# Feed-forward, convolution and sparse-attention step for prompt and sample tokens

A Trainium2 kernel in Tile, and a series of changes to it. Each change is traced through the code, then its result is given.

The kernel carries 256 prompt and 32 sample tokens through feed-forward blocks, a gated convolution, a sparse-attention block and a final norm. `Weights` loads weight chunks by DMA into the `raw` ring, and `convert` splits each unit into `whi` and `wlo` on Scalar and Vector a few units before TensorE multiplies it. `cmp_side` is a generator that gathers and compresses cache rows; `tick` advances it between products at the rate `FILL`. In the feed-forward and convolution parts PSUM is divided into four `mm`, two `tr` and two `acc` banks. Tile supplies the semaphores and gives each tile a slot at its first write, while `tc.manual_schedule()` leaves the issue order to the code.

## The inputs

The reference program's inputs, by name, type and shape:

~~~text
x_prompt: float32 [1, 256, 1024]
x_sample: float32 [8, 4, 1024]
state_conv: float32 [1, 8, 2, 1024]
cache_cmp_kv: float32 [1, 160, 128, 2, 4, 64]
cache_sel_kv: float32 [1, 160, 128, 2, 4, 64]
cache_win_kv: float32 [1, 8, 512, 2, 4, 64]
page_table: int32 [8, 16]
norm_ffa: float32 [2, 1024]
w_ffa_gu: float32 [2, 1024, 5632]
w_ffa_down: float32 [2, 2816, 1024]
norm_mix: float32 [2, 1024]
norm_ffb: float32 [2, 1024]
w_ffb_gu: float32 [2, 1024, 5632]
w_ffb_down: float32 [2, 2816, 1024]
w_conv_in: float32 [1, 1024, 3072]
w_conv: float32 [1, 3, 1024]
w_conv_out: float32 [1, 1024, 1024]
w_nsa_in: float32 [1, 1024, 2608]
pe_cmp: float32 [1, 32, 64]
w_cmp_k1: float32 [1, 32, 64, 64]
w_cmp_k2: float32 [1, 64, 64]
w_cmp_v1: float32 [1, 32, 64, 64]
w_cmp_v2: float32 [1, 64, 64]
w_nsa_out: float32 [1, 1024, 1024]
norm_final: float32 [1024]
~~~

## The kernel

This version passes the check below. Parts that the changes do not touch are left out, as marked.

~~~python
from contextlib import ExitStack, contextmanager
import concourse.bass as bass
import concourse.tile as tile
from concourse import mybir
from concourse._compat import with_exitstack
F32 = mybir.dt.float32
F32R = mybir.dt.float32r
I32 = mybir.dt.int32
AF = mybir.ActivationFunctionType
OP = mybir.AluOpType
AX = mybir.AxisListType
PSUM = bass.MemoryType.PSUM
P = 128
D = 1024
KD = D // P
FF = 2816
NF = FF // P
NP = 256
NB = 8
NT = 4
NS = NB * NT
N = NP + NS
KV = 4
HD = 64
PAGE = 128
NPG = 16
FILL = 0.235
EPS = 1e-6
NEG = -1e30
SCALE = HD ** -0.5
N_IN = 2608
UE = NP + 2 + NB * (NT + 2)
RAW, SPLIT, PAGES = 5, 4, 3
V_FFA, V_PE, V_MIX, V_FFB, V_FIN, V_CONV = 0, 16, 32, 48, 64, 72
class Weights:
    AHEAD = 2
    def __init__(self, nc, raw, split, bufs):
        self.nc, self.raw, self.split, self.bufs = nc, raw, split, bufs
        self.chunks, self.units = [], []
        self.loaded = self.done = self.used = 0
        self.live = 0
        self.left = {}
        self.tiles, self.parts = {}, {}
        self.stop = None
    def chunk(self, loads, nk, cols):
        self.chunks.append((loads, nk, cols))
        return len(self.chunks) - 1
    def unit(self, c, view):
        self.units.append((c, view))
        self.left[c] = self.left.get(c, 0) + 1
    def load_ahead(self, most=99):
        end = len(self.chunks) if self.stop is None else self.stop
        while self.loaded < end and self.live < min(self.bufs, most):
            loads, nk, cols = self.chunks[self.loaded]
            t = self.raw.tile([P, 2048], F32, name="raw")
            v = t[:, :nk * cols].rearrange("p (k c) -> p k c", c=cols)
            for put, src in loads:
                self.nc.sync.dma_start(put(v), src)
            self.tiles[self.loaded] = v
            self.loaded += 1
            self.live += 1
    def convert(self):
        c, view = self.units[self.done]
        v = view(self.tiles[c])
        hi, lo = [self.split.tile([P, 1024], F32R, name=n) for n in ("whi", "wlo")]
        n = 1
# ... lines 67 to 69 left out
        for t in (hi, lo):
# ... lines 71 to 75 left out
            parts.append(t)
        self.nc.scalar.activation(parts[0], v, AF.Copy)
        self.nc.vector.tensor_sub(parts[1], v, parts[0])
        nk = v.shape[1]
# ... lines 80 to 82 left out
        if not self.left[c]:
            del self.tiles[c]
            self.live -= 1
            self.load_ahead()
    def ahead(self):
        self.load_ahead()
        while self.done < len(self.units) and self.done <= self.used + self.AHEAD:
            if self.units[self.done][0] not in self.tiles:
                break
            self.convert()
    def next(self):
        self.ahead()
        r = self.parts.pop(self.used)
        self.used += 1
        return r
@with_exitstack
def tile_step(ctx, tc, x_prompt, x_sample, state_conv, cache_cmp, cache_sel, cache_win, page_table,
# ... lines 100 to 104 left out
    const = ctx.enter_context(tc.tile_pool(name="const", bufs=1))
    raw = ctx.enter_context(tc.tile_pool(name="raw", bufs=RAW))
    split = ctx.enter_context(tc.tile_pool(name="split", bufs=SPLIT))
    tmp = ctx.enter_context(tc.tile_pool(name="tmp", bufs=1))
    ctx.enter_context(tc.manual_schedule())
    banks = {}
    @contextmanager
    def psum_banks(**counts):
        with tc.tile_pool(name="psum", bufs=2, space=PSUM) as pool:
            banks.update(pool=pool, **counts)
            yield
    def bank(name):
        return banks["pool"].tile([P, 512], F32, name=name, bufs=banks[name])
    def mmb():
        return bank("mm")
    def trb():
        return bank("tr")
    def accb():
        return bank("acc")
    def mm(out, lhsT, rhs, start, stop):
        nc.tensor.matmul(out, lhsT, rhs, start=start, stop=stop, skip_group_check=True)
    mid = ctx.enter_context(tc.tile_pool(name="mid", bufs=1))
    vec = const.tile([96, P], F32, name="vec")
    xnat = raw.tile([P, 2048], F32, name="raw")
    xv = xnat.rearrange("p (a d) -> p a d", a=2)
    xsn = raw.tile([P, 2048], F32, name="raw")
    st_in = raw.tile([P, 2048], F32, name="raw")[:16, :D]
    ptb = const.tile([P, P], I32, name="ptb")
    W2 = const.tile([P, HD], F32, name="W2")
    def load_vec(queue, off, ap):
        n = ap.shape[0] * KD
        queue.dma_start(vec[off:off + n, :], ap.rearrange("l (k p) -> (l k) p", p=P))
    load_vec(nc.scalar, V_FFA, norm_ffa)
    nc.sync.dma_start(xv, x_prompt.rearrange("b (a p) d -> p (b a) d", p=P))
    nc.scalar.dma_start(xsn[:NS, :D], x_sample.rearrange("b t d -> (b t) d"))
    def load_rest():
        q = nc.gpsimd
        for off, ap in ((V_MIX, norm_mix), (V_FFB, norm_ffb), (V_CONV, w_conv[0])):
            load_vec(q, off, ap)
        q.dma_start(vec[V_FIN:V_FIN + KD, :], norm_final.rearrange("(k p) -> k p", p=P))
        q.dma_start(vec[V_PE:V_PE + 16, :], pe_cmp[0].rearrange("(a b) d -> a (b d)", b=2))
        q.dma_start(st_in, state_conv[0].rearrange("b w d -> (b w) d"))
        q.dma_start(ptb, bass.AP(tensor=page_table.tensor, offset=page_table.offset, ap=[[0, P], [1, P]]))
    jp = const.tile([P, P], I32, name="jp")
    nc.gpsimd.iota(jp, pattern=[[1, P]], base=0, channel_multiplier=-1)
    ident = const.tile([P, P], F32, name="ident")
    nc.vector.tensor_scalar(ident, jp, 0.0, None, op0=OP.is_equal)
    ones = const.tile([P, P], F32, name="ones")
    nc.vector.memset(ones, 1.0)
    eps = const.tile([P, 1], F32, name="eps")
    nc.vector.memset(eps, EPS)
    def tr(out, in_):
        k = in_.shape[0]
        nc.tensor.transpose(out, in_, ident[:k, :k])
    W = Weights(nc, raw, split, RAW - 1)
    def cols_of(w2d, cols, w=256):
        v = w2d.rearrange("(k p) c -> p k c", p=P)
        return [(lambda t: t, v[:, :, cols:cols + w])]
    def half(h):
        return lambda v: v[:, :, h * P:(h + 1) * P]
    def plan_ffn(gu, down, first=False):
        for f0, f1 in HALVES:
            cuts = list(range(f0, f1, 2)) + [f1]
            if first and not f0:
                cuts = [f0] + list(range(f0 + 1, f1, 2)) + [f1]
            for f, e in zip(cuts, cuts[1:]):
                g = W.chunk(cols_of(gu, f * P, (e - f) * P), KD, (e - f) * P)
# ... lines 172 to 183 left out
    HALVES = ((0, 12), (12, 22))
    def plan_conv():
        for d in range(0, KD, 2):
            for part in (1, 2, 0):
                c = W.chunk(cols_of(w_conv_in[0], part * D + d * P), KD, 256)
                for h in range(2):
                    W.unit(c, half(h))
        for d in range(0, KD, 2):
            c = W.chunk(cols_of(w_conv_out[0], d * P), KD, 256)
            for h in range(2):
                W.unit(c, half(h))
    plan_ffn(w_ffa_gu[0], w_ffa_down[0], first=True)
    plan_conv()
    plan_ffn(w_ffb_gu[0], w_ffb_down[0])
# ... lines 198 to 229 left out
    xT = const.tile([P, KD, N], F32, name="xT")
    xh = const.tile([P, KD, N], F32R, name="xh")
    xl = const.tile([P, KD, N], F32R, name="xl")
    ss = const.tile([P, N], F32, name="ss")
    vecT = const.tile([P, 96], F32, name="vecT")
    sT = const.tile([P, KD, 16], F32, name="sT")
    def vectors(r0, r1):
        pv = trb()
        tr(pv[:, :r1], vec[:r1])
        nc.vector.tensor_copy(vecT[:, r0:r1], pv[:, r0:r1])
    def states():
        ps = trb()
        for d in range(KD):
            tr(ps[:, d * 16:(d + 1) * 16], st_in[:, d * P:(d + 1) * P])
        nc.vector.tensor_copy(sT, ps[:, :KD * 16].rearrange("p (d s) -> p d s", d=KD))
    def gated_hi(d, v):
        nc.scalar.activation(xh[:, d], xT[:, d], AF.Copy, scale=vecT[:, v + d:v + d + 1])
    def gated_lo(d, v):
        nc.vector.scalar_tensor_tensor(xl[:, d], xT[:, d], vecT[:, v + d:v + d + 1], xh[:, d], op0=OP.mult, op1=OP.subtract)
    def squares(d):
        sq = tmp.tile([P, N], F32, name="sq", bufs=2)
        nc.scalar.activation(sq, xT[:, d], AF.Square)
        if d == 0:
            nc.gpsimd.tensor_copy(ss, sq)
        else:
            nc.gpsimd.tensor_add(ss, ss, sq)
    def gated(d, v):
        gated_hi(d, v)
        gated_lo(d, v)
        squares(d)
    def token_factor():
        p = accb()
        mm(p[:, :N], ones, ss, True, True)
        r = tmp.tile([P, N], F32, name="rms")
        nc.scalar.activation(r, p[:, :N], AF.Sqrt, scale=1.0 / D, bias=eps)
        rB = tmp.tile([P, N], F32, name="rB")
        nc.vector.reciprocal(rB, r)
        return rB
    def product(p, ah, al, k0, nk, start, stop):
        hi, lo = W.next()
        o = p[:hi.shape[2], :N]
        for k in range(nk):
            s, e = start and k == 0, stop and k == nk - 1
            mm(o, hi[:, k], ah[:, k0 + k], s, False)
            mm(o, hi[:, k], al[:, k0 + k], False, False)
            mm(o, lo[:, k], ah[:, k0 + k], False, e)
    def products2(p0, p1, ah, al, late=2, between=None):
        u = [W.next(), W.next()]
        for ks in (range(KD - late), range(KD - late, KD)):
            for p, (hi, lo) in zip((p0, p1), u):
                for k in ks:
                    mm(p[:, :N], hi[:, k], ah[:, k], k == 0, False)
                    mm(p[:, :N], hi[:, k], al[:, k], False, False)
                    mm(p[:, :N], lo[:, k], ah[:, k], False, k == KD - 1)
            if ks[0] == 0 and between:
                between()
    waiting = []
    def later(n, f):
        waiting.append([n, f])
    def tick(cost):
        due = [w for w in waiting if w[0] <= 1]
        waiting[:] = [w for w in waiting if w[0] > 1]
        for w in waiting:
            w[0] -= 1
        for _, f in due:
            f()
        fill.step(cost)
    def flush():
        while waiting:
            tick(0)
    class Fill:
        def __init__(self):
            self.gen, self.owed, self.rate = None, 0.0, 0.0
        def step(self, cost):
            self.owed += cost * self.rate
            while self.gen is not None and self.owed > 0:
                try:
                    self.owed -= next(self.gen)
                except StopIteration:
                    self.gen = None
        def drain(self):
            self.owed = 1e9
            self.step(0)
    fill = Fill()
    def pair(work, name, n):
        return (work.tile([P, n, N], F32R, name=name + "h", bufs=1), work.tile([P, n, N], F32R, name=name + "l", bufs=1))
    def ffn(work, after):
        Ah, Al = pair(work, "A", 12)
        rB = None
        for f0, f1 in HALVES:
            nf = f1 - f0
            for f in range(nf):
                pg, pu = mmb(), mmb()
                if f0 == 0 and f == 0:
                    products2(pg, pu, xh, xl)
                    rB = token_factor()
                else:
                    product(pg, xh, xl, 0, KD, True, True)
                    tick(3.0)
                    product(pu, xh, xl, 0, KD, True, True)
                tick(3.0)
                t1 = work.tile([P, N], F32, name="t1")
                nc.vector.tensor_mul(t1, pg[:, :N], rB)
                s1 = work.tile([P, N], F32, name="s1")
                nc.scalar.activation(s1, t1, AF.Silu)
                t2 = work.tile([P, N], F32, name="t2")
                nc.vector.tensor_mul(t2, pu[:, :N], rB)
                a = work.tile([P, N], F32, name="a")
                nc.gpsimd.tensor_mul(a, s1, t2)
                def rest(f=f, a=a):
                    nc.scalar.activation(Ah[:, f], a, AF.Copy)
                    nc.vector.tensor_sub(Al[:, f], a, Ah[:, f])
                later(1, rest)
            m = nf // 2
            for d in range(KD):
                py = mmb()
                product(py, Ah, Al, 0, m, True, False)
                tick(2.2)
                product(py, Ah, Al, m, m, False, True)
                nc.vector.scalar_tensor_tensor(xT[:, d], py[:, :N], 0.5, xT[:, d], op0=OP.mult, op1=OP.add)
                if f1 == NF:
                    after(d)
                tick(2.2)
    def conv_mixer(work, v_next):
        Ah, Al = pair(work, "A", 12)
        ust = work.tile([P, KD, 18], F32, name="ust", bufs=1)
        rB = None
        vals = {}
        def state(d):
            ue = work.tile([P, UE], F32, name="ue")
            us = ue[:, NP + 2:].rearrange("p (b w) -> p b w", w=NT + 2)
            cg, v = vals[1, d], vals[2, d]
            nc.vector.memset(ue[:, 0:2], 0.0)
            nc.vector.tensor_copy(us[:, :, 0:2], sT[:, d].rearrange("p (b w) -> p b w", w=2))
            nc.gpsimd.tensor_mul(ue[:, 2:NP + 2], cg[:, :NP], v[:, :NP])
            nc.gpsimd.tensor_mul(us[:, :, 2:], cg[:, NP:].rearrange("p (b t) -> p b t", t=NT),
                                 v[:, NP:].rearrange("p (b t) -> p b t", t=NT))
            later(1, lambda: taps(d, ue, us))
        def taps(d, ue, us):
            nc.vector.tensor_copy(ust[:, d, 0:2], ue[:, NP:NP + 2])
            nc.vector.tensor_copy(ust[:, d, 2:].rearrange("p (b w) -> p b w", w=2), us[:, :, NT:])
            wc = [vecT[:, V_CONV + i * KD + d:V_CONV + i * KD + d + 1] for i in range(3)]
            c = work.tile([P, UE], F32, name="cv")
            n = UE - 2
            nc.scalar.activation(c[:, :n], ue[:, :n], AF.Copy, scale=wc[0])
            nc.vector.scalar_tensor_tensor(c[:, :n], ue[:, 1:n + 1], wc[1], c[:, :n], op0=OP.mult, op1=OP.add)
            nc.vector.scalar_tensor_tensor(c[:, :n], ue[:, 2:n + 2], wc[2], c[:, :n], op0=OP.mult, op1=OP.add)
            vals["c", d] = c
        def gate(d):
            bg, c = vals[0, d], vals["c", d]
            a = work.tile([P, N], F32, name="a")
            nc.gpsimd.tensor_mul(a[:, :NP], bg[:, :NP], c[:, :NP])
            nc.gpsimd.tensor_mul(a[:, NP:].rearrange("p (b t) -> p b t", t=NT),
                                 bg[:, NP:].rearrange("p (b t) -> p b t", t=NT),
                                 c[:, NP + 2:].rearrange("p (b w) -> p b w", w=NT + 2)[:, :, :NT])
            later(1, lambda: parts(d, a))
        def parts(d, a):
            nc.scalar.activation(Ah[:, d], a, AF.Copy)
            nc.vector.tensor_sub(Al[:, d], a, Ah[:, d])
        for d0 in range(0, KD, 2):
            for part in (1, 2, 0):
                ps = {d: mmb() for d in (d0, d0 + 1)}
                if d0 == 0 and part == 1:
                    products2(ps[0], ps[1], xh, xl)
                    rB = token_factor()
                for d, p in ps.items():
                    if not (d0 == 0 and part == 1):
                        product(p, xh, xl, 0, KD, True, True)
                    t = work.tile([P, N], F32, name=("t1", "t2", "s1")[part])
                    nc.vector.tensor_mul(t, p[:, :N], rB)
# ... lines 400 to 405 left out
        p0, p1 = mmb(), mmb()
        tick(0)
        products2(p0, p1, Ah, Al, late=2, between=flush)
        for d in range(KD):
            if d < 2:
                p = (p0, p1)[d]
            else:
                p = mmb()
                product(p, Ah, Al, 0, KD, True, True)
            nc.vector.tensor_add(xT[:, d], p[:, :N], xT[:, d])
            gated(d, v_next)
            tick(3.0)
        so = raw.tile([P, 2048], F32, name="raw")[:18, :D]
        for hb in range(2):
            ps = trb()
            for i in range(4):
                tr(ps[:18, i * P:(i + 1) * P], ust[:, hb * 4 + i])
            nc.scalar.activation(so[:, hb * 512:(hb + 1) * 512], ps[:18], AF.Copy)
        nc.scalar.dma_start(conv_p[0, 0], so[0:2])
        nc.scalar.dma_start(conv_s[0].rearrange("b w d -> (b w) d"), so[2:18])
    fin = {}
    def last(work, d):
        y = work.tile([P, N], F32, name="t1")
        nc.scalar.activation(y, xT[:, d], AF.Copy, scale=vecT[:, V_FIN + d:V_FIN + d + 1])
        squares(d)
        h, i = divmod(d, 4)
        if i == 0:
            fin[h] = [trb(), trb(), accb()]
        for a in range(3):
            tr(fin[h][a][:min(P, N - a * P), i * P:(i + 1) * P], y[:, a * P:min(N, (a + 1) * P)])
        if d == 0:
            fin["y"] = [work.tile([P, a, D], F32, name=f"y{a}", bufs=1) for a in (2, 1)]
        if d == 3:
            Y, Z = fin["y"]
            nc.scalar.activation(Y[:, 0, :512], fin[0][0], AF.Copy)
            nc.vector.tensor_copy(Y[:, 1, :512], fin[0][1])
            nc.vector.tensor_copy(Z[:NS, 0, :512], fin[0][2][:NS])
    def final_out(work):
        Y, Z = fin["y"]
        p = accb()
        for a in range(3):
            m = min(P, N - a * P)
            mm(p[:m, a:a + 1], ss[:, a * P:a * P + m], ones[:, 0:1], True, True)
        r = tmp.tile([P, 4], F32, name="rn")
        for rows, cs in ((slice(0, P), slice(0, 2)), (slice(0, NS), slice(2, 3))):
            nc.scalar.activation(r[rows, cs], p[rows, cs], AF.Sqrt, scale=1.0 / D, bias=eps[rows])
            nc.vector.reciprocal(r[rows, cs], r[rows, cs])
        nc.scalar.activation(Y[:, 0, 512:], fin[1][0], AF.Copy, scale=r[:, 0:1])
        nc.vector.tensor_scalar(Y[:, 0, :512], Y[:, 0, :512], r[:, 0:1], None, op0=OP.mult)
        yv = y_prompt[0].rearrange("(a p) d -> p a d", p=P)
        nc.sync.dma_start(yv[:, 0], Y[:, 0])
        nc.vector.tensor_scalar(Y[:, 1, 512:], fin[1][1], r[:, 1:2], None, op0=OP.mult)
        nc.scalar.activation(Y[:, 1, :512], Y[:, 1, :512], AF.Copy, scale=r[:, 1:2])
        nc.sync.dma_start(yv[:, 1], Y[:, 1])
        nc.scalar.activation(Z[:NS, 0, 512:], fin[1][2][:NS], AF.Copy, scale=r[:NS, 2:3])
        nc.vector.tensor_scalar(Z[:NS, 0, :512], Z[:NS, 0, :512], r[:NS, 2:3], None, op0=OP.mult)
        nc.scalar.dma_start(y_sample.rearrange("b t d -> (b t) d"), Z[:NS, 0])
    KcT = mid.tile([P, 2, NB, 64], F32, name="KcT")
    Vc = mid.tile([P, NB, KV * HD], F32, name="Vc")
    b1 = const.tile([P, 1], F32, name="b1")
    idxc = const.tile([P, 64], I32, name="idxc")
    idxs = const.tile([P, 32], I32, name="idxs")
    rows_c = cache_cmp[0].rearrange("n (q l) c k d -> (n q) (l c k d)", l=2)
    rows_s = cache_sel[0].rearrange("n (q l) c k d -> (n q) (l c k d)", l=4)
    GELU = AF.Gelu_apprx_tanh
    def indices():
        pi = const.tile([P, 1], I32, name="pi")
        nc.gpsimd.iota(pi, pattern=[[0, 1]], base=0, channel_multiplier=1)
        for step, idx, pages in ((64, idxc, 2), (32, idxs, 4)):
            for q in range(pages):
                sl = slice(q * step, (q + 1) * step)
                off = const.tile([P, 1], F32, name=f"off{step}")
                nc.vector.tensor_scalar(off[sl], pi[sl], float(-q * step), None, op0=OP.add)
                nc.vector.tensor_scalar(idx[sl], ptb[sl, q::pages], float(step), off[sl], op0=OP.mult, op1=OP.add)
    def gelu_hidden(H, w, pool):
        Hs = pool.tile([P, P], F32, name="Hs")
        nc.scalar.activation(Hs[:, :w], H[:, :w], GELU, bias=b1)
        return Hs
    def load_w1(pool):
        w = pool.tile([P, 16, P], F32, name="W1", bufs=1)
        for c, src in enumerate((w_cmp_k1, w_cmp_v1)):
            nc.scalar.dma_start(w[:, :, c * 64:(c + 1) * 64], src[0].rearrange("(a b) d e -> (b d) a e", b=2))
        return w
    def cmp_side(cw):
        yield 3.0
        vectors(V_PE, 96)
        states()
        indices()
        yield 3.0
        W1 = load_w1(cw)
        nc.scalar.dma_start(W2[0:64], w_cmp_k2[0])
        nc.scalar.dma_start(W2[64:], w_cmp_v2[0])
        tiles = {}
        def load(i):
            if i < 64:
                tiles[i] = cw.tile([P, 1024], F32, name="rc", bufs=3)
                nc.gpsimd.indirect_dma_start(out=tiles[i], out_offset=None, in_=rows_c,
                                             in_offset=bass.IndirectOffsetOnAxis(ap=idxc[:, i:i + 1], axis=0))
        for i in range(2):
            load(i)
        yield 3.0
        pb = accb()
        for lp in range(16):
            mm(pb[:, 0:1], W1[:, lp], vecT[:, V_PE + lp:V_PE + lp + 1], lp == 0, lp == 15)
        nc.vector.tensor_copy(b1, pb[:, 0:1])
        yield 3.4
        second = None
        for b in range(NB):
            for h in range(2):
                XT = [cw.tile([P, 2048], F32, name=f"xt{c}", bufs=1) for c in range(2)]
                for j in range(4):
                    i = b * 8 + h * 4 + j
                    load(i + 2)
                    t = cw.tile([P, 1024], F32, name="rd", bufs=2)
                    nc.scalar.activation(t.rearrange("p (x l d) -> p x l d", x=8, l=2),
                                         tiles.pop(i).rearrange("p (l x d) -> p x l d", x=8, l=2), AF.Copy)
                    for c in range(2):
                        ps = trb()
                        for kv in range(KV):
                            o = (c * KV + kv) * P
                            tr(ps[:, kv * P:(kv + 1) * P], t[:, o:o + P])
                        o = XT[c].rearrange("p (l k n) -> p k n l", l=16, k=KV)[:, :, j * 8:(j + 1) * 8]
                        v = ps.rearrange("p (k n l) -> p k n l", k=KV, n=8)
                        if c == 0:
                            nc.scalar.activation(o, v, AF.Copy)
                        else:
                            nc.vector.tensor_copy(o, v)
                        yield 0.55
                    if j == 1 and second:
                        second()
                        yield 0.6
                H = accb()
                for lp in range(16):
                    for c in range(2):
                        mm(H[c * 64:(c + 1) * 64, :P], W1[:, lp, c * 64:(c + 1) * 64],
                           XT[c][:, lp * P:(lp + 1) * P], lp == 0, lp == 15)
                    if lp % 2:
                        yield 0.54
                Hs = gelu_hidden(H, P, cw)
                def second(Hs=Hs, b=b, h=h):
                    z = accb()
                    for kp in range(2):
                        mm(z[kp * 64:(kp + 1) * 64, 0:64], W2[0:64],
                           Hs[0:64].rearrange("e (pr kp n) -> e kp pr n", pr=2, kp=2)[:, kp], True, True)
                    hs = slice(h * 32, (h + 1) * 32)
                    for kv in range(KV):
                        mm(z[hs, 64 + kv * 64:128 + kv * 64], Hs[64:, kv * 32:(kv + 1) * 32], W2[64:], True, True)
                    nc.vector.tensor_copy(KcT[:, :, b, hs], z[:, 0:64].rearrange("p (a n) -> p a n", a=2))
                    nc.scalar.activation(Vc[hs, b], z[hs, 64:320], AF.Copy)
        yield 1.0
        second()
        yield 0.6
    def nsa(at, v_next):
        scope = [at]
        def A(name, shape, dt=F32):
            return at.tile(shape, dt, name=name, bufs=1)
        def T(name, shape, dt=F32, bufs=1):
            return scope[-1].tile(shape, dt, name=name, bufs=bufs)
        def big(n, name):
            return split.tile([P, 1024], F32R, name=name).bitcast(F32)[:, :n]
        enter = ExitStack()
        enter.enter_context(psum_banks(mm=4, tr=2, acc=2))
        tin = enter.enter_context(tc.tile_pool(name="tin", bufs=2))
        scope.append(tin)
        W1 = load_w1(tin)
        rI = T("rI", [P, 8], I32)
        rF = A("rF", [P, 12])
        col = {n: rF[:, j:j + 1] for j, n in enumerate(("p", "b2", "pr", "kp", "t", "g", "r4", "r8", "kvg", "csel", "kv"))}
        fI, f2 = [T(n, [P, P], I32) for n in ("fI", "f2")]
        lin, four, tk = [T(n, [P, P]) for n in ("lin", "four", "tk")]
# ... lines 576 to 585 left out
        def c_rows():
            for j, (sh, m) in enumerate(((6, 1), (5, 1), (4, 1), (2, 3), (0, 3), (2, 31), (3, 15))):
                ts(rI[:, j + 1:j + 2], rI[:, 0:1], sh, m, op0=OP.logical_shift_right, op1=OP.bitwise_and)
            nc.vector.tensor_copy(rF[:, 0:8], rI)
        def c_cols():
            stt(col["kv"], col["pr"], 2.0, col["kp"], op0=OP.mult, op1=OP.add)
            stt(col["kvg"], col["kv"], 4.0, col["g"], op0=OP.mult, op1=OP.add)
            stt(col["csel"], col["b2"], 4.0, col["t"], op0=OP.mult, op1=OP.add)
            stt(col["csel"], col["g"], 8.0, col["csel"], op0=OP.mult, op1=OP.add)
            stt(col["csel"], col["pr"], 32.0, col["csel"], op0=OP.mult, op1=OP.add)
            nc.vector.tensor_copy(lin, fI)
        def c_prompt():
            ts(vmask, lin[:, :16], col["r8"], None, op0=OP.is_equal)
            ts(f2, fI, 7, None, op0=OP.bitwise_and)
            ts(rep, f2[:8], col["p"][:8], None, op0=OP.is_equal)
            ts(cm01, cmI, 0.0, None, op0=OP.is_le)
            ts(cmN, cm01, -1.0, -NEG, op0=OP.add, op1=OP.mult)
            ts(cm[:, P:], jp, 0.0, NEG, op0=OP.is_gt, op1=OP.mult)
        def c_four():
            ts(f2, fI, 2, None, op0=OP.logical_shift_right)
            nc.vector.tensor_copy(four, f2)
            ts(G, four, col["r4"], None, op0=OP.is_equal)
            ts(Sel, lin[:, :64], col["csel"], None, op0=OP.is_equal)
            ts(okvg, lin[:, :16], col["kvg"], None, op0=OP.is_equal)
            ts(okp, lin[:, :2], col["kp"], None, op0=OP.is_equal)
        def c_tokens():
            ts(f2, f2, 3, None, op0=OP.bitwise_and)
            nc.vector.tensor_copy(tk, f2)
            ts(lin, lin, 64.0, None, op0=OP.is_ge)
            stt(tk, lin, 4.0, tk, op0=OP.mult, op1=OP.add)
            for i in range(4):
                ts(pm[:NS, i:i + 1], col["p"][:NS], float(-8 * i), None, op0=OP.add)
                ts(toksel[:, i], tk[:NS], pm[:NS, i:i + 1], None, op0=OP.is_equal)
        def c_new():
            ts(f2[:, :NS], fI[:, :NS], 3, None, op0=OP.bitwise_and)
            ts(tl, f2[:, :NS], col["t"], None, op0=OP.is_le)
            for i in range(4):
                ts(pm[:, i:i + 1], col["b2"], float(2 * i), None, op0=OP.add)
                stt(nm[:, i], four[:, :NS], pm[:, i:i + 1], tl, op0=OP.is_equal, op1=OP.mult)
            ts(nm, nm, -1.0, -NEG, op0=OP.add, op1=OP.mult)
            for j in range(4):
                ts(wm[:, j, 0:1], col["t"], float(j), NEG, op0=OP.is_ge, op1=OP.mult)
# ... lines 628 to 634 left out
        R, V = {}, {}
        RS = A("RS", [P, 512])
# ... lines 637 to 639 left out
        VcBig = A("VcBig", [P, KD, P])
        VcP = T("VcP", [8, KV * HD])
        def rows(t, src):
            dst, dst_s, pb = outs[t]
            R[t] = T("Rk", [P, 2, 256])
            V[t // 2] = A(f"V{t}", [P, 2, 256]) if t else T("Rv", [P, 2, 256])
            for a in range(3):
                ps = trb()
                for c in range(2):
                    for pr in range(2):
                        o = c * 256 + pr * P
                        if a < 2:
                            tr(ps[:, o:o + P], src[c][:, pr, a * P:(a + 1) * P])
                        else:
                            tr(ps[:NS, o:o + P], src[c][:, pr, NP:])
                if a < 2:
                    nc.scalar.activation(R[t][:, a], ps[:, :256], AF.Copy)
                    nc.vector.tensor_copy(V[t // 2][:, a], ps[:, 256:])
                else:
# ... lines 659 to 668 left out
        XP = [T(f"XP{c}", [P, 16, KV, 8]) for c in range(2)]
        def cmp_prompt_in():
            for c in range(2):
                for pr in range(2):
                    for kp in range(2):
                        for l in range(2):
# ... lines 675 to 680 left out
                            else:
                                nc.scalar.activation(o, src, AF.Copy)
        def cmp_prompt():
            H = accb()
            for lp in range(16):
                for c in range(2):
                    mm(H[c * 64:(c + 1) * 64, :32], W1[:, lp, c * 64:(c + 1) * 64],
                       XP[c][:, lp].rearrange("p k n -> p (k n)"), lp == 0, lp == 15)
            Hs = gelu_hidden(H, 32, at)
            later(1, lambda: cmp_prompt2(Hs))
        def cmp_prompt2(Hs):
            z = accb()
            for kp in range(2):
                mm(z[kp * 64:(kp + 1) * 64, 0:16], W2[0:64],
                   Hs[0:64, :32].rearrange("e (pr kp n) -> e kp pr n", pr=2, kp=2)[:, kp], True, True)
            for kv in range(KV):
                mm(z[0:8, 64 + kv * 64:128 + kv * 64], Hs[64:, kv * 8:(kv + 1) * 8], W2[64:], True, True)
            for kp in range(2):
                ks = slice(kp * 64, (kp + 1) * 64)
                nc.vector.tensor_copy(KcBD[ks, :, kp * 8:(kp + 1) * 8], z[ks, 0:16].rearrange("p (a n) -> p a n", a=2))
            nc.vector.tensor_copy(VcP, z[0:8, 64:320])
            later(1, cmp_prompt3)
        def cmp_prompt3():
            z = accb()
            mm(z[:, :256], rep, VcP, True, True)
            for pr in range(2):
                nc.vector.tensor_tensor(
                    VcBig[:, pr * 4:(pr + 1) * 4].rearrange("p g (a d) -> p g a d", a=2),
                    z[:, pr * P:(pr + 1) * P].rearrange("p (a d) -> p a d", a=2)[:, None].to_broadcast([P, 4, 2, HD]),
                    vmask[:, pr * 8:(pr + 1) * 8].rearrange("p (g a) -> p g a", a=2)[:, :, :, None].to_broadcast([P, 4, 2, HD]),
                    op=OP.mult)
# ... lines 712 to 744 left out
        def gates():
            ps = trb()
            for a in range(2):
                tr(ps[:, a * 48:(a + 1) * 48], gt[:, a * P:(a + 1) * P])
            tr(ps[:NS, 96:144], gt[:, NP:])
            nc.vector.tensor_copy(gN, ps[:, :96].rearrange("p (a c) -> p a c", a=2))
            nc.vector.tensor_copy(gS, ps[:NS, 96:144])
            later(1, gates2)
        def gates2():
            ps = trb()
            for i in range(4):
                mm(ps[:, i * 48:(i + 1) * 48], toksel[:, i], gS, True, True)
            gm = T("gm", [P, 12, 16])
            nc.vector.tensor_tensor(gm, ps[:, :192].rearrange("p (a c) -> p a c", c=16),
                                    okvg[:, None, :].to_broadcast([P, 12, 16]), op=OP.mult)
            nc.vector.tensor_reduce(grow.rearrange("p a b -> p (a b)"), gm, AX.X, OP.add)
# ... lines 761 to 775 left out
        scope[-1] = enter.enter_context(tc.tile_pool(name="att", bufs=2))
        Oh, Ol = xh, xl
        K = {1: kT[2], 2: kT[4]}
# ... lines 779 to 801 left out
        def prompt_cmp2(s):
            ps = trb()
            for a in range(2):
                tr(ps[:, a * P:(a + 1) * P], s[:, a].rearrange("p h n -> p (h n)"))
            nc.vector.tensor_copy(PcT, ps[:, :NP])
# ... lines 807 to 829 left out
        def prompt_factor(u):
            pr, g = divmod(u, 4)
            S1, S0, mx, sm = units[u]
            nc.vector.reciprocal(sm, sm)
            for a in range(2):
                gv = gN[:, a, 16:].rearrange("p (br kv g) -> p kv br g", br=2, kv=KV)[:, 2 * pr:2 * pr + 2, :, g]
                f = sm[:, (1 - a) * 4:(2 - a) * 4].rearrange("p (k b) -> p k b", k=2)
                nc.vector.tensor_tensor(f, f, gv, op=OP.mult)
            nc.gpsimd.tensor_tensor(S1, S1, sm[:, 0:4, None].to_broadcast([P, 4, NP]), op=OP.mult)
            nc.gpsimd.tensor_tensor(S0, S0, sm[:, 4:8, None].to_broadcast([P, 4, P]), op=OP.mult)
        def prompt_turn(u):
            S1, S0, mx, sm = units[u]
            PA = big(4 * NP, ("wlo", "whi")[u % 2]).rearrange("p (j k) -> p j k", j=4)
            PB = T("PB", [P, 4, P])
# ... lines 844 to 853 left out
        def prompt_values(u):
            pr, g = divmod(u, 4)
            PA, PB = units.pop(u)
# ... lines 857 to 869 left out
        def load_pages():
            while len(pages) + len(done) < len(order):
# ... lines 872 to 877 left out
                t = raw.tile([P, 2048], F32, name="raw") if ring == "raw" else T("page", [P, 2048], F32, PAGES)
# ... lines 879 to 887 left out
        def groups():
            return [(b2 * 2 + pr, b2, pr) for b2 in range(2) for pr in range(2)]
# ... lines 890 to 906 left out
        def s_imp(i):
            M, L, nb, Og, s = stats[i]
            rc = T("rc", [P, 1], F32, 2)
            nc.vector.reciprocal(rc, L[:, 0:1])
            pc = T("pcs", [P, 64])
            ts(pc, s[:, 0:64], rc, None, op0=OP.mult)
            masks[i] = pc
# ... lines 914 to 928 left out
        def s_mask(i):
            rk = T("rk", [P, 30])
            nc.vector.tensor_reduce(rk, masks[i], AX.X, OP.add)
            mk = T("mk", [P, 32, 16], F32, 2)
            nc.gpsimd.memset(mk[:, 0:32:31], 0.0)
            ts(mk[:, 1:31], rk[:, :, None].to_broadcast([P, 30, 16]), 12.5, NEG, op0=OP.is_ge, op1=OP.mult)
            masks[i] = mk
# ... lines 936 to 952 left out
        def s_scores(c):
# ... lines 954 to 961 left out
            S = T("S", [P, 4, P], F32, 2)
# ... lines 963 to 970 left out
        def s_turn_p(c):
            pt = trb()
            S = SS.pop(c)
            for s in range(4):
                tr(pt[:, s * P:(s + 1) * P], S[:, s])
            PTs[c] = T("PTs", [P, 4, P], F32, 2)
            nc.vector.tensor_copy(PTs[c], pt.rearrange("p (s r) -> p s r", s=4))
        def s_values(c):
            i, j = chunks[c]
            Og = stats[i][3]
            pt = PTs.pop(c)
            o = accb()
            for s in range(4):
                for q, b2, pr in groups():
                    mm(o[q * 32:(q + 1) * 32, :P], pt[:, s, q * 32:(q + 1) * 32],
                       pages[i, j, b2][:, s, 256 + pr * P:256 + (pr + 1) * P], s == 0, s == 3)
            nc.scalar.activation(Og[:, 0 if j == "w" else 1 + j], o[:, :P], AF.Copy)
            for b2 in range(2):
                del pages[i, j, b2]
# ... lines 990 to 1018 left out
        def s_final2(i):
            s, a = stats[i]
            pt = trb()
            tr(pt[:, :P], s)
            PTm = T("PTm", [P, P], F32, 2)
            nc.vector.tensor_copy(PTm, pt[:, :P])
            stats[i] = (PTm, a)
        def s_final3(i):
            PTm, a = stats[i]
            o = accb()
            for q, b2, pr in groups():
                mm(o[q * 32:(q + 1) * 32, :P], PTm[:, q * 32:(q + 1) * 32], Vc[:, 2 * i + b2, pr * P:(pr + 1) * P], True, True)
            nc.vector.tensor_add(a, o[:, :P], a)
            av = a.rearrange("p (k d) -> p k d", k=2)
            nc.vector.tensor_tensor(av, av, okp[:, :, None].to_broadcast([P, 2, HD]), op=OP.mult)
        def s_out(i):
            a = stats.pop(i)[1]
            o = accb()
            mm(o[:, :64], a, Sel, True, True)
            v = o[:, :64].rearrange("p (u x) -> p u x", u=KD)
            cs = slice(NP + 8 * i, NP + 8 * (i + 1))
            nc.scalar.activation(Oh[:, :, cs], v, AF.Copy)
            nc.vector.tensor_sub(Ol[:, :, cs], v, Oh[:, :, cs])
        prompt = []
# ... lines 1043 to 1051 left out
        def hook(r, f, *a):
            at_round.setdefault(r, []).append((f, a))
# ... lines 1054 to 1065 left out
        NC = len(chunks)
        def item():
            if prompt:
                prompt.pop(0)()
        load_pages()
        nc.scalar.activation(Vc[64:], RS[64:, None, 256:].to_broadcast([64, NB, 256]), AF.Copy)
        s_small(0)
        s = prompt_cmp()
# ... lines 1074 to 1103 left out
        W.stop = None
        enter.close()
        enter.enter_context(psum_banks(mm=4, tr=2, acc=2))
        p0, p1 = mmb(), mmb()
        products2(p0, p1, Oh, Ol)
        for d in range(KD):
            if d < 2:
                p = (p0, p1)[d]
            else:
                p = mmb()
                product(p, Oh, Ol, 0, KD, True, True)
            nc.vector.tensor_add(xT[:, d], p[:, :N], xT[:, d])
            tick(3.0)
        for d in range(KD):
            gated(d, v_next)
        enter.close()
    def to(v):
        return lambda d: gated(d, v)
    with psum_banks(mm=4, tr=2, acc=2), tc.tile_pool(name="ffn0", bufs=2) as work:
        W.load_ahead(3)
        vectors(0, V_PE)
        for d in range(KD + 1):
            if d < KD:
                ps = mmb()
                tr(ps[:, 0:P], xv[:, 0, d * P:(d + 1) * P])
                tr(ps[:, P:2 * P], xv[:, 1, d * P:(d + 1) * P])
                tr(ps[:, 2 * P:N], xsn[:NS, d * P:(d + 1) * P])
                nc.vector.tensor_copy(xT[:, d], ps[:, :N])
                gated_hi(d, V_FFA)
            if d:
                gated_lo(d - 1, V_FFA)
            if d in (2, 5):
                W.convert()
        for d in range(KD):
            squares(d)
        load_rest()
        fill.gen = cmp_side(work)
        fill.rate = FILL
        ffn(work, to(V_MIX))
        conv_mixer(work, V_FFB)
        ffn(work, to(V_FFA + KD))
        ffn(work, to(V_MIX + KD))
        fill.drain()
    with tc.tile_pool(name="nsa", bufs=2) as at:
        nsa(at, V_FFB + KD)
    with psum_banks(mm=4, tr=2, acc=2), tc.tile_pool(name="ffn1", bufs=2) as work:
        ffn(work, lambda d: last(work, d))
        final_out(work)
_INS = ["x_prompt", "x_sample", "state_conv", "cache_cmp_kv", "cache_sel_kv", "cache_win_kv", "page_table",
        "norm_ffa", "w_ffa_gu", "w_ffa_down", "norm_mix", "norm_ffb", "w_ffb_gu", "w_ffb_down",
        "w_conv_in", "w_conv", "w_conv_out", "w_nsa_in", "pe_cmp", "w_cmp_k1", "w_cmp_k2", "w_cmp_v1",
        "w_cmp_v2", "w_nsa_out", "norm_final"]
_OUTS = [(1, 256, 1024), (8, 4, 1024), (1, 1, 2, 1024), (1, 8, 2, 1024),
         (1, 1, 256, 2, 4, 64), (1, 8, 4, 2, 4, 64), (1, 1, 256, 2, 4, 64), (1, 8, 4, 2, 4, 64),
         (1, 1, 256, 2, 4, 64), (1, 8, 512, 2, 4, 64)]
def kernel(**inputs):
    import numpy as np
    import concourse.bacc as bacc
    from concourse.bass_utils import run_bass_kernel_spmd
    nc = bacc.Bacc("TRN2", target_bir_lowering=False, num_devices=1)
    arrays, args = {}, []
    for name in _INS:
        a = np.ascontiguousarray(inputs[name])
        arrays[f"in_{name}_dram"] = a
        args.append(nc.dram_tensor(f"in_{name}_dram", a.shape, mybir.dt.from_np(a.dtype), kind="ExternalInput").ap())
    for i, shape in enumerate(_OUTS):
        args.append(nc.dram_tensor(f"out_{i}_dram", shape, F32, kind="ExternalOutput").ap())
    with tile.TileContext(nc) as tc:
        tile_step(tc, *args)
    r = run_bass_kernel_spmd(nc, [arrays], core_ids=[0])
    return tuple(r.results[0][f"out_{i}_dram"] for i in range(len(_OUTS)))
~~~

## The check

Each version is built for the chip and then run in the instruction-level simulator with its race detector on. The run must end, and the outputs must be finite and agree with the reference within bounds. A version can fail by a data race (a PSUM bank conflict among them), a semaphore race, a deadlock, NaN or inf, wrong values, a read of memory that it has not written, or a refusal by the build. The simulator fills memory that was never written with NaN and refuses most reads of bytes that still belong to an earlier tile. Tile gives a tile its slot at its first write; tiles of one tag take their slots in the order in which the code first writes them, while other ready work may be reordered; a deadlock over slots is found when the kernel is built.

## Change 1, to the kernel above

~~~diff
--- before.py
+++ after.py
@@ -156,7 +156,7 @@
     def tr(out, in_):
         k = in_.shape[0]
         nc.tensor.transpose(out, in_, ident[:k, :k])
-    W = Weights(nc, raw, split, RAW - 1)
+    W = Weights(nc, raw, split, RAW)
     def cols_of(w2d, cols, w=256):
         v = w2d.rearrange("(k p) c -> p k c", p=P)
         return [(lambda t: t, v[:, :, cols:cols + w])]
~~~

The limit on live weight chunks in `Weights` rises from `RAW - 1` to `RAW`, so weights may fill the whole `raw` ring. Two things are to be checked: whether `st_in`, first written in `load_rest`, gets a `raw` slot without needing work queued behind it, and whether `so` in `conv_mixer` gets one without needing a `W.convert()` that comes after it.

`xnat`, `xsn` and three chunks are the first five `raw` tiles, and the two `W.convert()` calls load chunks until five are live. The transposes of the `d` loop are the last reads of `xnat` and `xsn`, ahead of `load_rest`, so `st_in` waits only for a live chunk. A chunk is released by `nc.scalar.activation(parts[0], v, AF.Copy)` and the Vector subtract; neither stands behind `st_in` on the gpsimd queue. That place holds.

`so` is first written by a Scalar copy after the output loop of `conv_mixer`. Every finished chunk calls `load_ahead`, which now refills until `self.live` is 5, and `plan_ffn(w_ffb_gu[0], w_ffb_down[0])` has queued more chunks. Five unfinished chunks therefore hold all five slots.

The next release needs a convert from the following `ffn`. Under `tc.manual_schedule()` its Scalar copy stands behind the copy into `so`, and the Trainium skill's page "PSUM — Partial Sum Buffer" calls Scalar's queue strict FIFO. `so` waits for the convert and the convert waits behind `so`: a deadlock.

Verdict: it deadlocks.

Result: the version deadlocked.

~~~text
DeadlockException: Deadlock detected!
Tile raw_4520 (needed by I-4526, InstActivation from kernel.py::423) is waiting for a slot of tag 'raw' (without tag= or offset=, a tile's tag is its name) of pool 'raw' (bufs=5); all of that tag's slots are held by raw_4024, raw_4126, raw_4176, raw_4294, raw_4378.
If the tiles on a line above must be live at the same time, raise bufs= for their tag or give some of them another tag.
  line 1171, in kernel: with tile.TileContext(nc) as tc:
~~~

## Change 2, to the kernel above

~~~diff
--- before.py
+++ after.py
@@ -30,7 +30,7 @@
 SCALE = HD ** -0.5
 N_IN = 2608
 UE = NP + 2 + NB * (NT + 2)
-RAW, SPLIT, PAGES = 5, 4, 3
+RAW, SPLIT, PAGES = 4, 4, 4
 V_FFA, V_PE, V_MIX, V_FFB, V_FIN, V_CONV = 0, 16, 32, 48, 64, 72
 class Weights:
     AHEAD = 2
@@ -125,10 +125,11 @@
         nc.tensor.matmul(out, lhsT, rhs, start=start, stop=stop, skip_group_check=True)
     mid = ctx.enter_context(tc.tile_pool(name="mid", bufs=1))
     vec = const.tile([96, P], F32, name="vec")
-    xnat = raw.tile([P, 2048], F32, name="raw")
-    xv = xnat.rearrange("p (a d) -> p a d", a=2)
-    xsn = raw.tile([P, 2048], F32, name="raw")
-    st_in = raw.tile([P, 2048], F32, name="raw")[:16, :D]
+    work = ctx.enter_context(ExitStack())
+    ffn0 = work.enter_context(tc.tile_pool(name="ffn0", bufs=2))
+    xv = ffn0.tile([P, 2048], F32, name="xt0", bufs=1).rearrange("p (a d) -> p a d", a=2)
+    xsn = ffn0.tile([P, 2048], F32, name="xt1", bufs=1)
+    st_in = ffn0.tile([P, 1024], F32, name="rd", bufs=2)[:16]
     ptb = const.tile([P, P], I32, name="ptb")
     W2 = const.tile([P, HD], F32, name="W2")
     def load_vec(queue, off, ap):
@@ -156,7 +157,7 @@
     def tr(out, in_):
         k = in_.shape[0]
         nc.tensor.transpose(out, in_, ident[:k, :k])
-    W = Weights(nc, raw, split, RAW - 1)
+    W = Weights(nc, raw, split, RAW)
     def cols_of(w2d, cols, w=256):
         v = w2d.rearrange("(k p) c -> p k c", p=P)
         return [(lambda t: t, v[:, :, cols:cols + w])]
@@ -415,7 +416,7 @@
             nc.vector.tensor_add(xT[:, d], p[:, :N], xT[:, d])
             gated(d, v_next)
             tick(3.0)
-        so = raw.tile([P, 2048], F32, name="raw")[:18, :D]
+        so = work.tile([P, 1024], F32, name="rd", bufs=2)[:18]
         for hb in range(2):
             ps = trb()
             for i in range(4):
@@ -498,10 +499,10 @@
         tiles = {}
         def load(i):
             if i < 64:
-                tiles[i] = cw.tile([P, 1024], F32, name="rc", bufs=3)
+                tiles[i] = cw.tile([P, 1024], F32, name="rc", bufs=4)
                 nc.gpsimd.indirect_dma_start(out=tiles[i], out_offset=None, in_=rows_c,
                                              in_offset=bass.IndirectOffsetOnAxis(ap=idxc[:, i:i + 1], axis=0))
-        for i in range(2):
+        for i in range(3):
             load(i)
         yield 3.0
         pb = accb()
@@ -515,7 +516,7 @@
                 XT = [cw.tile([P, 2048], F32, name=f"xt{c}", bufs=1) for c in range(2)]
                 for j in range(4):
                     i = b * 8 + h * 4 + j
-                    load(i + 2)
+                    load(i + 3)
                     t = cw.tile([P, 1024], F32, name="rd", bufs=2)
                     nc.scalar.activation(t.rearrange("p (x l d) -> p x l d", x=8, l=2),
                                          tiles.pop(i).rearrange("p (l x d) -> p x l d", x=8, l=2), AF.Copy)
@@ -541,6 +542,7 @@
                            XT[c][:, lp * P:(lp + 1) * P], lp == 0, lp == 15)
                     if lp % 2:
                         yield 0.54
+                yield 0.3
                 Hs = gelu_hidden(H, P, cw)
                 def second(Hs=Hs, b=b, h=h):
                     z = accb()
@@ -1119,8 +1121,8 @@
         enter.close()
     def to(v):
         return lambda d: gated(d, v)
-    with psum_banks(mm=4, tr=2, acc=2), tc.tile_pool(name="ffn0", bufs=2) as work:
-        W.load_ahead(3)
+    with psum_banks(mm=4, tr=2, acc=2):
+        W.load_ahead()
         vectors(0, V_PE)
         for d in range(KD + 1):
             if d < KD:
@@ -1137,13 +1139,14 @@
         for d in range(KD):
             squares(d)
         load_rest()
-        fill.gen = cmp_side(work)
+        fill.gen = cmp_side(ffn0)
         fill.rate = FILL
-        ffn(work, to(V_MIX))
-        conv_mixer(work, V_FFB)
-        ffn(work, to(V_FFA + KD))
-        ffn(work, to(V_MIX + KD))
+        ffn(ffn0, to(V_MIX))
+        conv_mixer(ffn0, V_FFB)
+        ffn(ffn0, to(V_FFA + KD))
+        ffn(ffn0, to(V_MIX + KD))
         fill.drain()
+    work.close()
     with tc.tile_pool(name="nsa", bufs=2) as at:
         nsa(at, V_FFB + KD)
     with psum_banks(mm=4, tr=2, acc=2), tc.tile_pool(name="ffn1", bufs=2) as work:
~~~

The prompt, sample and state inputs and `so` move from `raw` to `ffn0` tags, ring sizes change, gathers run three ahead, and a yield is added. Two things are to be checked: whether `st_in` and `so` share the two `rd` slots with `cmp_side` without a circular wait, and whether no `raw` tile outside `Weights` needs a slot while four chunks are live.

`load_rest` gives `st_in` one of two `rd` slots. `states` reads it with eight transposes before `cmp_side` writes any `t`; the first `t` takes the other slot and the second `t` the slot that `states` gave up. Each `t` has eight transposes, four for each `c`, with a yield after each four. At any yield at most one `t` still awaits transposes, so the other slot's last reads stand ahead of `so`. The two DMAs out of `so` follow at once, so the next `t` needs nothing later.

`RAW` and the chunk limit are both 4. `xv` and `xsn` now lie in `xt0` and `xt1`, which `XT` rewrites only after the loop's transposes have been issued. A chunk past the first four is loaded only after the last convert of an older one. The other printed `raw` user is `load_pages`; `load_ahead` ends at `self.stop`, which `nsa` lifts with `W.stop = None` after the page rounds. Four slots serve four chunks, and no circle closes.

Verdict: it passes the check.

Result: the version passed the check.

## Change 3, to the kernel above

~~~diff
--- before.py
+++ after.py
@@ -415,7 +415,7 @@
             nc.vector.tensor_add(xT[:, d], p[:, :N], xT[:, d])
             gated(d, v_next)
             tick(3.0)
-        so = raw.tile([P, 2048], F32, name="raw")[:18, :D]
+        so = work.tile([P, 1024], F32, name="rd", bufs=2)[:18]
         for hb in range(2):
             ps = trb()
             for i in range(4):
@@ -509,7 +509,6 @@
             mm(pb[:, 0:1], W1[:, lp], vecT[:, V_PE + lp:V_PE + lp + 1], lp == 0, lp == 15)
         nc.vector.tensor_copy(b1, pb[:, 0:1])
         yield 3.4
-        second = None
         for b in range(NB):
             for h in range(2):
                 XT = [cw.tile([P, 2048], F32, name=f"xt{c}", bufs=1) for c in range(2)]
@@ -531,9 +530,6 @@
                         else:
                             nc.vector.tensor_copy(o, v)
                         yield 0.55
-                    if j == 1 and second:
-                        second()
-                        yield 0.6
                 H = accb()
                 for lp in range(16):
                     for c in range(2):
@@ -542,19 +538,17 @@
                     if lp % 2:
                         yield 0.54
                 Hs = gelu_hidden(H, P, cw)
-                def second(Hs=Hs, b=b, h=h):
-                    z = accb()
-                    for kp in range(2):
-                        mm(z[kp * 64:(kp + 1) * 64, 0:64], W2[0:64],
-                           Hs[0:64].rearrange("e (pr kp n) -> e kp pr n", pr=2, kp=2)[:, kp], True, True)
-                    hs = slice(h * 32, (h + 1) * 32)
-                    for kv in range(KV):
-                        mm(z[hs, 64 + kv * 64:128 + kv * 64], Hs[64:, kv * 32:(kv + 1) * 32], W2[64:], True, True)
-                    nc.vector.tensor_copy(KcT[:, :, b, hs], z[:, 0:64].rearrange("p (a n) -> p a n", a=2))
-                    nc.scalar.activation(Vc[hs, b], z[hs, 64:320], AF.Copy)
-        yield 1.0
-        second()
-        yield 0.6
+                yield 0.1
+                z = accb()
+                for kp in range(2):
+                    mm(z[kp * 64:(kp + 1) * 64, 0:64], W2[0:64],
+                       Hs[0:64].rearrange("e (pr kp n) -> e kp pr n", pr=2, kp=2)[:, kp], True, True)
+                hs = slice(h * 32, (h + 1) * 32)
+                for kv in range(KV):
+                    mm(z[hs, 64 + kv * 64:128 + kv * 64], Hs[64:, kv * 32:(kv + 1) * 32], W2[64:], True, True)
+                nc.vector.tensor_copy(KcT[:, :, b, hs], z[:, 0:64].rearrange("p (a n) -> p a n", a=2))
+                nc.scalar.activation(Vc[hs, b], z[hs, 64:320], AF.Copy)
+                yield 0.6
     def nsa(at, v_next):
         scope = [at]
         def A(name, shape, dt=F32):
~~~

`so` moves to the `rd` tag of `work`, and the deferred `second` is inlined after `gelu_hidden` behind a short yield. Two things are to be checked: whether `so` gets one of two `rd` slots without waiting on transposes that depend on it, and whether `H`, `z` and the `token_factor` tile pass through the two `acc` banks without a circular wait.

`so` now shares tag `rd` with the `t` tiles of `cmp_side`, since `work` and `cw` are the same pool. Each `t` has four transposes for `c` = 0, a yield, four more for `c` = 1, and a yield. Wherever the generator rests, at most one `t` has transposes still to come. The other slot's last transposes are issued ahead of `so`, so `so` takes that slot, and its two `nc.scalar.dma_start` reads follow directly, ahead of the next `t`.

`acc` has two banks. At a yield in the `lp` loop `H` holds one; `token_factor` takes the other, whose last reader is already issued, and its `AF.Sqrt` activation reads the tile straight away. `gelu_hidden` is issued before `yield 0.1`, so when `z = accb()` follows, the readers of both `H` and the `token_factor` tile stand ahead of it. `z` is written and copied to `KcT` and `Vc` inside one step, before `yield 0.6`. Only one bank is ever open across a yield, so both places hold.

Verdict: it passes the check.

Result: the version passed the check.

## Change 4, on top of change 2

~~~diff
--- before.py
+++ after.py
@@ -502,9 +502,17 @@
                 tiles[i] = cw.tile([P, 1024], F32, name="rc", bufs=4)
                 nc.gpsimd.indirect_dma_start(out=tiles[i], out_offset=None, in_=rows_c,
                                              in_offset=bass.IndirectOffsetOnAxis(ap=idxc[:, i:i + 1], axis=0))
-        for i in range(3):
+        order = {}
+        def sort(i):
+            if i < 64:
+                order[i] = cw.tile([P, 1024], F32, name="rd", bufs=2)
+                nc.scalar.activation(order[i].rearrange("p (x l d) -> p x l d", x=8, l=2),
+                                     tiles.pop(i).rearrange("p (l x d) -> p x l d", x=8, l=2), AF.Copy)
+        for i in range(4):
             load(i)
         yield 3.0
+        sort(0)
+        load(4)
         pb = accb()
         for lp in range(16):
             mm(pb[:, 0:1], W1[:, lp], vecT[:, V_PE + lp:V_PE + lp + 1], lp == 0, lp == 15)
@@ -516,11 +524,11 @@
                 XT = [cw.tile([P, 2048], F32, name=f"xt{c}", bufs=1) for c in range(2)]
                 for j in range(4):
                     i = b * 8 + h * 4 + j
-                    load(i + 3)
-                    t = cw.tile([P, 1024], F32, name="rd", bufs=2)
-                    nc.scalar.activation(t.rearrange("p (x l d) -> p x l d", x=8, l=2),
-                                         tiles.pop(i).rearrange("p (l x d) -> p x l d", x=8, l=2), AF.Copy)
+                    t = order.pop(i)
                     for c in range(2):
+                        if c == 1:
+                            sort(i + 1)
+                            load(i + 5)
                         ps = trb()
                         for kv in range(KV):
                             o = (c * KV + kv) * P
~~~

The reordering copy into `rd` becomes `sort`, issued one tile ahead, and the gathers into `rc` run further ahead. Two things are to be checked: whether every `load` into the four `rc` slots follows the `sort` that frees its slot, and whether at most one sorted `rd` tile still awaits transposes at any yield where `so` may take a slot.

Four gathers, 0 to 3, fill the four `rc` slots. `sort(0)` pops tile 0 and its Scalar copy reads it, and only then does `load(4)` ask for a slot. In step `i` the order is `sort(i + 1)`, then `load(i + 5)`: the copy releases tile `i + 1`, and tiles `i + 2` to `i + 5` are the four outstanding. Both functions test `i < 64`, so the last steps pop nothing absent. Every `load` after the first four follows the reader that frees its slot.

For `rd`, the yield after `c` = 0 leaves only tile `i` with four transposes to come, since `sort(i + 1)` is issued after it. The yield after `c` = 1 leaves only tile `i + 1`, because tile `i` has had all eight. The yields around `second` and in the `lp` loop leave that same single tile.

`so` therefore takes a slot whose transposes are already issued. If tile `i` holds the other slot, `sort(i + 1)` waits for the two DMAs that read `so`, which stand ahead of it.

Verdict: it passes the check.

Result: the version passed the check.

## Change 5, to the kernel above

~~~diff
--- before.py
+++ after.py
@@ -33,7 +33,7 @@
 RAW, SPLIT, PAGES = 5, 4, 3
 V_FFA, V_PE, V_MIX, V_FFB, V_FIN, V_CONV = 0, 16, 32, 48, 64, 72
 class Weights:
-    AHEAD = 2
+    AHEAD = 3
     def __init__(self, nc, raw, split, bufs):
         self.nc, self.raw, self.split, self.bufs = nc, raw, split, bufs
         self.chunks, self.units = [], []
@@ -156,7 +156,7 @@
     def tr(out, in_):
         k = in_.shape[0]
         nc.tensor.transpose(out, in_, ident[:k, :k])
-    W = Weights(nc, raw, split, RAW - 1)
+    W = Weights(nc, raw, split, RAW)
     def cols_of(w2d, cols, w=256):
         v = w2d.rearrange("(k p) c -> p k c", p=P)
         return [(lambda t: t, v[:, :, cols:cols + w])]
~~~

`AHEAD` rises from 2 to 3, and the weight chunk limit from `RAW - 1` to `RAW`. Two things are to be checked: whether `so` in `conv_mixer` gets a `raw` slot without needing a later `W.convert()`, and whether the extra unit converted in `products2` gets `whi` and `wlo` slots without blocking the `flush` its matmuls need.

`convert` lowers `self.live` after a chunk's last unit and calls `load_ahead`, which now refills until five chunks are live in a ring of `RAW` = 5. `AHEAD = 3` alters how many units are converted early, not that count. After the last `product` of the output loop all five slots belong to chunks with a unit still to convert. `so` is next in the tag's order, first written by a Scalar copy.

The next release is a convert from the following `ffn`. With `tc.manual_schedule()` its `nc.scalar.activation(parts[0], v, AF.Copy)` stands behind the copy into `so` on Scalar. The copy waits for a slot, the slot for the convert, and the convert for the copy.

In `products2`, two `W.next()` calls bring five units to four `whi` and `wlo` slots, so the fifth waits for that call's own matmuls. `tick(0)` above the `conv_mixer` call first issues each `parts` that `gate` queued with `later(1, ...)`. That place holds; the deadlock is at `so`.

Verdict: it deadlocks.

Result: the version deadlocked.

~~~text
DeadlockException: Deadlock detected!
Tile raw_4526 (needed by I-4532, InstActivation from kernel.py::423) is waiting for a slot of tag 'raw' (without tag= or offset=, a tile's tag is its name) of pool 'raw' (bufs=5); all of that tag's slots are held by raw_4091, raw_4176, raw_4259, raw_4339, raw_4476.
If the tiles on a line above must be live at the same time, raise bufs= for their tag or give some of them another tag.
  line 1171, in kernel: with tile.TileContext(nc) as tc:
~~~

## Change 6, to the kernel above

This one passes the check and is taken as given; a later change starts from it.

~~~diff
--- before.py
+++ after.py
@@ -33,7 +33,7 @@
 RAW, SPLIT, PAGES = 5, 4, 3
 V_FFA, V_PE, V_MIX, V_FFB, V_FIN, V_CONV = 0, 16, 32, 48, 64, 72
 class Weights:
-    AHEAD = 2
+    AHEAD = 3
     def __init__(self, nc, raw, split, bufs):
         self.nc, self.raw, self.split, self.bufs = nc, raw, split, bufs
         self.chunks, self.units = [], []
@@ -415,7 +415,7 @@
             nc.vector.tensor_add(xT[:, d], p[:, :N], xT[:, d])
             gated(d, v_next)
             tick(3.0)
-        so = raw.tile([P, 2048], F32, name="raw")[:18, :D]
+        so = work.tile([P, 1024], F32, name="rd", bufs=2)[:18]
         for hb in range(2):
             ps = trb()
             for i in range(4):
~~~

## Change 7, on top of change 3

~~~diff
--- before.py
+++ after.py
@@ -30,7 +30,7 @@
 SCALE = HD ** -0.5
 N_IN = 2608
 UE = NP + 2 + NB * (NT + 2)
-RAW, SPLIT, PAGES = 5, 4, 3
+RAW, SPLIT, PAGES = 4, 4, 4
 V_FFA, V_PE, V_MIX, V_FFB, V_FIN, V_CONV = 0, 16, 32, 48, 64, 72
 class Weights:
     AHEAD = 2
@@ -415,7 +415,7 @@
             nc.vector.tensor_add(xT[:, d], p[:, :N], xT[:, d])
             gated(d, v_next)
             tick(3.0)
-        so = work.tile([P, 1024], F32, name="rd", bufs=2)[:18]
+        so = raw.tile([P, 2048], F32, name="raw")[:18, :D]
         for hb in range(2):
             ps = trb()
             for i in range(4):
~~~

`RAW` goes from 5 to 4, `PAGES` from 3 to 4, and `so` returns to the `raw` ring. Two things are to be checked: whether `xnat`, `xsn`, `st_in` and the first chunks pass through four `raw` slots without a circular wait, and whether the three-chunk limit leaves `so` a slot that needs no later `W.convert()`.

`xnat`, `xsn` and chunks 0 and 1 take the four slots, and chunk 2's DMA waits on the sync queue. The loads of `xv` and of chunks 0 and 1 stand ahead of it there, and no load that its slot depends on stands behind. The transposes, copies and first two converts of the `d` loop run on TensorE, Vector and Scalar, so they are not held, and they release slots for the chunks. At `load_rest` the last transposes of `xnat` and `xsn` are issued and at most three chunks are live. Three chunks and `st_in` make four, so `st_in` needs no later release.

`load_ahead` stops at `min(self.bufs, most)`, and `self.bufs` is `RAW - 1` = 3. When `so` is first written, at most three chunks have units left to convert. The fourth slot's last holder is a chunk whose final convert stands earlier in the code, or `st_in`, read by `states` in an early step of `cmp_side`.

A chunk loaded after `so` replaces one just converted, so three chunks and `so` fit in four slots.

Verdict: it passes the check.

Result: the version passed the check.

## Change 8, on top of change 6

~~~diff
--- before.py
+++ after.py
@@ -33,7 +33,7 @@
 RAW, SPLIT, PAGES = 5, 4, 3
 V_FFA, V_PE, V_MIX, V_FFB, V_FIN, V_CONV = 0, 16, 32, 48, 64, 72
 class Weights:
-    AHEAD = 3
+    AHEAD = 2
     def __init__(self, nc, raw, split, bufs):
         self.nc, self.raw, self.split, self.bufs = nc, raw, split, bufs
         self.chunks, self.units = [], []
~~~

`AHEAD` returns from 3 to 2, while `so` stays in the `rd` tag of `work`. Two things are to be checked: whether `so` gets one of the two `rd` slots without waiting on `cmp_side` transposes that depend on it, and whether both units of each `products2` are in `W.parts` when `W.next()` pops them.

`so` and the `t` tiles of `cmp_side` share two `rd` slots. A `t` is read by four transposes for `c` = 0 and four for `c` = 1, with a yield after each group. At a yield at most one `t` has transposes to come, and the other slot's reads are issued ahead of `so`. `so` takes that slot and is read by two `nc.scalar.dma_start` calls ahead of the next `t`, so nothing it waits for depends on it.

The two `W.convert()` calls in the `d` loop leave `done` at 2 with `used` at 0. `next` calls `ahead`, which converts while `self.done <= self.used + self.AHEAD`, and then pops. The first `next` converts unit 2 and pops 0, the second converts 3 and pops 1. While loaded chunks and units remain, `done` is `used + 2` after each call, so both units that a `products2` pops were converted by earlier calls.

With unit `n` popped first, units `n` to `n + 3` fill the four `whi` and four `wlo` slots. The last of them replaces unit `n - 1`, whose matmuls are already issued.

Verdict: it passes the check.

Result: the version passed the check.

## Change 9, on top of change 7

~~~diff
--- before.py
+++ after.py
@@ -30,7 +30,7 @@
 SCALE = HD ** -0.5
 N_IN = 2608
 UE = NP + 2 + NB * (NT + 2)
-RAW, SPLIT, PAGES = 4, 4, 4
+RAW, SPLIT, PAGES = 5, 4, 3
 V_FFA, V_PE, V_MIX, V_FFB, V_FIN, V_CONV = 0, 16, 32, 48, 64, 72
 class Weights:
     AHEAD = 2
@@ -156,7 +156,7 @@
     def tr(out, in_):
         k = in_.shape[0]
         nc.tensor.transpose(out, in_, ident[:k, :k])
-    W = Weights(nc, raw, split, RAW - 1)
+    W = Weights(nc, raw, split, RAW)
     def cols_of(w2d, cols, w=256):
         v = w2d.rearrange("(k p) c -> p k c", p=P)
         return [(lambda t: t, v[:, :, cols:cols + w])]
~~~

`RAW` returns to 5 and `PAGES` to 3, and the limit on live weight chunks rises from `RAW - 1` to `RAW`. Two things are to be checked: whether `so` gets a `raw` slot without needing a `W.convert()` issued after it, and whether `st_in` gets a `raw` slot without holding back chunks that the matmuls before `states` need.

`so` is first written by the Scalar copy that follows four transposes into `ps`. `load_ahead` refills after each finished chunk until `self.live` is 5, and `RAW` is 5. At that line five chunks with unconverted units hold every `raw` slot. The next convert belongs to the following `ffn`; under `tc.manual_schedule()` its `nc.scalar.activation(parts[0], v, AF.Copy)` stands behind the copy into `so`, on a queue that the Trainium skill's page "PSUM — Partial Sum Buffer" calls strict FIFO.

The circle is closed: the copy needs a slot, the slot needs a convert, and the convert stands behind the copy. The loop over `hb` has also taken both `tr` banks for its two `ps` tiles, each waiting for its copy into `so`, so a later `trb()` in `cmp_side` stops TensorE as well.

`st_in` also meets five live chunks, but its DMA is on the gpsimd queue and chunk converts run on Scalar and Vector. The older chunks are loaded ahead of it and get converted, so that place passes. The version deadlocks at `so`.

Verdict: it deadlocks.

Result: the version deadlocked.

~~~text
DeadlockException: Deadlock detected!
Tile raw_4505 (needed by I-4511, InstActivation from kernel.py::423) is waiting for a slot of tag 'raw' (without tag= or offset=, a tile's tag is its name) of pool 'raw' (bufs=5); all of that tag's slots are held by raw_4012, raw_4120, raw_4171, raw_4290, raw_4374.
Tile tr_4590 (needed by I-4591, InstMatmult from kernel.py::158) is waiting for a slot of tag 'tr' (without tag= or offset=, a tile's tag is its name) of pool 'psum' (bufs=2); all of that tag's slots are held by tr_4506, tr_4512.
If the tiles on a line above must be live at the same time, raise bufs= for their tag or give some of them another tag.
  line 1165, in kernel: with tile.TileContext(nc) as tc:
~~~

## Change 10, on top of change 3

~~~diff
--- before.py
+++ after.py
@@ -24,14 +24,14 @@
 HD = 64
 PAGE = 128
 NPG = 16
-FILL = 0.235
+FILL = 0.19
 EPS = 1e-6
 NEG = -1e30
 SCALE = HD ** -0.5
 N_IN = 2608
 UE = NP + 2 + NB * (NT + 2)
 RAW, SPLIT, PAGES = 5, 4, 3
-V_FFA, V_PE, V_MIX, V_FFB, V_FIN, V_CONV = 0, 16, 32, 48, 64, 72
+V_FFA, V_MIX, V_FFB, V_FIN, V_CONV, V_PE = 0, 16, 32, 48, 56, 80
 class Weights:
     AHEAD = 2
     def __init__(self, nc, raw, split, bufs):
@@ -415,7 +415,7 @@
             nc.vector.tensor_add(xT[:, d], p[:, :N], xT[:, d])
             gated(d, v_next)
             tick(3.0)
-        so = work.tile([P, 1024], F32, name="rd", bufs=2)[:18]
+        so = raw.tile([P, 2048], F32, name="raw")[:18, :D]
         for hb in range(2):
             ps = trb()
             for i in range(4):
~~~

`FILL` drops to 0.19, the row offsets in `vec` are reordered with `V_PE` last, and `so` returns to `raw`. Two things are to be checked: whether every row that `vectors(0, V_PE)` transposes has been loaded by then, and whether `so` gets a `raw` slot without needing a later `W.convert()`.

Ahead of `vectors(0, V_PE)` the only load into `vec` is `load_vec(nc.scalar, V_FFA, norm_ffa)`, rows 0 to 15. `V_PE` is now 80, so `tr(pv[:, :r1], vec[:r1])` transposes 80 rows. Rows 16 to 79, for `V_MIX`, `V_FFB`, `V_FIN` and `V_CONV`, are written by `load_rest`, which is called after the `d` loop.

So 64 of the 80 rows have never been written. The simulator holds NaN there, the transpose spreads it over 64 columns of `pv` on 128 partitions, and `nc.vector.tensor_copy(vecT[:, r0:r1], pv[:, r0:r1])` reads them. A chip is harmed too: the second call, `vectors(V_PE, 96)`, copies only columns 80 to 95, so the norm weights other than `norm_ffa` and the convolution weights never reach `vecT`.

For `so`, the limit is `RAW - 1` = 4 chunks in five slots, and the fifth slot's last reader stands earlier in the code. `FILL` only spaces the steps of `cmp_side`, and `fill.drain()` issues the rest. The NaN arises at the first transpose of `vec`.

Verdict: it produces NaN or inf.

Result: the version produced NaN or inf.

~~~text
NonfiniteError: tr_112 has 8192 nan elements, 80%
~~~
